# A change to a kernel

A Trainium2 kernel in raw Bass. Each change is traced through the code before it is run; then its result is given, and at the end why.

## The inputs

From the reference program:

~~~python
D_MODEL = 1024
BATCH = 1
SEQ = 512
DEPTH = 2
ATT_WIDTH = D_MODEL // 2
ATT_DIM = 64
ATT_HEADS = ATT_WIDTH // ATT_DIM
ATT_KV_HEADS = 2
KV_WIDTH = ATT_KV_HEADS * ATT_DIM
ROPE_DIM = ATT_DIM // 4
ROPE_THETA = 500000.0
CMP_BLOCK = 32
CMP_STRIDE = 16
SEL_BLOCK = 64
SEL_TOPK = 16
WINDOW = 512
Q_BLOCK = 128
FORCE_BONUS = 1.0e4
M_WIDTH = D_MODEL - ATT_WIDTH
M_HEADS = 4
M_DIM = M_WIDTH // M_HEADS
M_CHUNK = 64
M_CONV = 4
D_FF = ((8 * D_MODEL // 3 + 127) // 128) * 128
FFN_CONV = 3
RMS_EPS = 1e-6
IN_SIZES = (ATT_WIDTH, KV_WIDTH, KV_WIDTH, KV_WIDTH, KV_WIDTH, KV_WIDTH, KV_WIDTH,
            3 * ATT_HEADS, 2 * M_WIDTH, M_WIDTH, 2 * M_HEADS, M_WIDTH)
IN_COLS = sum(IN_SIZES)
kernel_name = 'hybrid_nsa_mlstm_convffn_adaln'
_drawn_inputs = setup_inputs
def setup_inputs(seed: int = 0) -> dict:
    key = jax.random.key(seed)
    ks = jax.random.split(key, 24)
    n = jax.random.normal
    L_ = DEPTH
    x = n(ks[0], (BATCH, SEQ, D_MODEL), jnp.float32)
    c = n(ks[1], (BATCH, D_MODEL), jnp.float32)
    offset = jax.random.randint(ks[2], (BATCH, 1), 0, 4096, dtype=jnp.int32)
    positions = offset + jnp.arange(SEQ, dtype=jnp.int32)[None, :]
    f_bias = jnp.linspace(3.0, 6.0, M_HEADS, dtype=jnp.float32)[None, :] + 0.1 * n(ks[3], (L_, M_HEADS))
    i_bias = 0.1 * n(ks[4], (L_, M_HEADS))
    return {
        'x': x,
        'c': c,
        'positions': positions,
        'norm1_g': 1.0 + 0.05 * n(ks[5], (L_, D_MODEL)),
        'norm2_g': 1.0 + 0.05 * n(ks[6], (L_, D_MODEL)),
        'ada_w': n(ks[7], (L_, D_MODEL, 6 * D_MODEL)) * (0.5 * D_MODEL ** -0.5),
        'ada_b': 0.02 * n(ks[8], (L_, 6 * D_MODEL)),
        'w_in': n(ks[9], (L_, D_MODEL, IN_COLS)) * D_MODEL ** -0.5,
        'cmp_pos': 0.1 * n(ks[10], (L_, 2, CMP_BLOCK, ATT_DIM)),
        'cmp_w1': n(ks[11], (L_, 2, CMP_BLOCK * ATT_DIM, ATT_DIM)) * (CMP_BLOCK * ATT_DIM) ** -0.5,
        'cmp_w2': n(ks[12], (L_, 2, ATT_DIM, ATT_DIM)) * ATT_DIM ** -0.5,
        'att_norm_g': 1.0 + 0.05 * n(ks[13], (L_, ATT_WIDTH)),
        'm_conv_w': n(ks[14], (L_, M_CONV, 2 * M_WIDTH)) * M_CONV ** -0.5,
        'm_conv_b': 0.02 * n(ks[15], (L_, 2 * M_WIDTH)),
        'm_gate_b': jnp.concatenate([i_bias, f_bias], axis=-1),
        'm_norm_g': 1.0 + 0.05 * n(ks[16], (L_, M_WIDTH)),
        'w_out': n(ks[17], (L_, D_MODEL, D_MODEL)) * D_MODEL ** -0.5,
        'ffn_up': n(ks[18], (L_, D_MODEL, 2 * D_FF)) * D_MODEL ** -0.5,
        'ffn_conv_w': n(ks[19], (L_, FFN_CONV, D_FF)) * FFN_CONV ** -0.5,
        'ffn_conv_b': 0.02 * n(ks[20], (L_, D_FF)),
        'ffn_down': n(ks[21], (L_, D_FF, D_MODEL)) * D_FF ** -0.5,
        'final_g': 1.0 + 0.05 * n(ks[22], (D_MODEL,)),
    }
def setup_inputs(seed=0):
    import zlib
    import numpy as np
    out = dict(_drawn_inputs(seed))
    spreads = {}
    factors = {'norm2_g': 2.8, 'att_norm_g': 3.295, 'm_conv_b': 8.0, 'm_norm_g': 3.756, 'ffn_conv_b': 8.0}
    for name, (base, spread) in spreads.items():
        noise = np.random.default_rng([zlib.crc32(name.encode()), seed]).standard_normal(out[name].shape)
        drawn = base * np.exp(spread * noise) if base else spread * noise
        out[name] = __import__('jax').numpy.asarray(drawn.astype(out[name].dtype))
    for name, factor in factors.items():
        out[name] = (out[name] * factor).astype(out[name].dtype)
    return out
~~~

## The kernel

This version passes the check below. Parts that the changes do not touch are left out, as marked.

~~~python
from contextlib import ExitStack
import numpy as np
import concourse.bass as bass
from concourse import mybir
dt = mybir.dt
F32, F32R, BF16 = dt.float32, dt.float32r, dt.bfloat16
ALU = mybir.AluOpType
ACT = mybir.ActivationFunctionType
AX = mybir.AxisListType
P = 128
D = 1024
T = 512
L = 2
KD = D // P
TT = T // P
F = 2816
KF = F // P
NH, DH, NG = 8, 64, 2
R = NH // NG
MH, MD = 4, 128
MC, FC = 4, 3
HALF = 8
CB, CS = 32, 16
# ... lines 24 to 31 left out
PARS = [("ada_b", 48), ("norm1_g", KD), ("norm2_g", KD), ("m_conv_w", 4 * KD), ("cmp_pos", CB),
        ("ffn_conv_b", KF), ("m_conv_b", KD), ("ffn_conv_w", 3 * KF), ("att_norm_g", KD // 2),
        ("m_norm_g", KD // 2)]
AB, N1, N2, MW, CP, FB, MB, FW, MG = (sum(n for _, n in PARS[:i]) for i in range(9))
NPAR = sum(n for _, n in PARS)
U_QKV, U_MV, U_MO, U_MQK, U_OUT, U_UP, U_DOWN, UNITS = 0, 6, 8, 10, 14, 18, 40, 52
SLOT = 2048
RAW, HI = 3, 2
AUNITS = 24
ARING = 4
EARLY = 8
# ... lines 43 to 48 left out
T_BANK = (4, 5, 7, 6)
NW = NH * TT
BH = 2
NB = NH // BH
# ... lines 53 to 59 stand in the diff
    before = [v for v in range(u) if slot_of(v) == slot_of(u)]
    return before[-1] + 1 if before else max(v for v in range(UNITS) if slot_of(v) == slot_of(u)) - UNITS + 1
def build(nc, x, c, positions, norm1_g, norm2_g, ada_w, ada_b, w_in, cmp_pos, cmp_w1, cmp_w2,
# ... lines 63 to 65 left out
    with ctx:
        cursor = [16512]
        def place(name, shape, dtype=F32, at=None):
            size = int(np.prod(shape[1:])) * (2 if dtype == BF16 else 4)
            if at is None:
# ... lines 71 to 87 left out
        asum = place("asum", [P, 2, T], at=hm_at)
# ... lines 89 to 100 left out
        par = place("par", [P, NPAR])
        cact = place("cact", [P, KD])
        mod = place("mod", [P, 48])
        am = place("am", [P, 2, KD])
# ... lines 105 to 109 left out
        a_raw = place("a_raw", [P, 2, SLOT])
# ... lines 111 to 134 left out
        a_slot = [a_raw[:, 0, :], a_raw[:, 1, :], a_mix[:, 0, :], a_mix[:, 1, :]]
# ... lines 136 to 144 left out
        gif = mix.place("gif", [P, TT, NGATE + 2 * MH])
        asum0 = place("asum0", [P, 2, T], at=mixt_at - 8256)
# ... lines 147 to 152 stand in the diff
        pos_i = place("pos_i", [P, TT], dt.int32, at=late + 4096)
        ang = place("ang", [P, TT, HALF], at=late + 4096 + 64)
# ... lines 155 to 182 left out
        psum = ctx.enter_context(nc.psum_tensor("psum", [P, 8, T], F32))
        bank = [psum[:, i, :] for i in range(8)]
        def sem(name):
            return ctx.enter_context(nc.semaphore(name))
# ... lines 187 to 192 stand in the diff
        s_const, s_ang, s_sin = sem("s_const"), sem("s_ang"), sem("s_sin")
        s_prT, s_pall, s_cact, s_xT = sem("s_prT"), sem("s_pall"), sem("s_cact"), sem("s_xT")
        s_hi, s_lo, s_used = sem("s_hi"), sem("s_lo"), sem("s_used")
        s_half = sem("s_half")
        s_aused, s_mod = sem("s_aused"), sem("s_mod")
        s_sqa, s_ss, s_ms, s_rt, s_dg, s_rb = (sem(n) for n in (
            "s_sqa", "s_ss", "s_ms", "s_rt", "s_dg", "s_rb"))
        s_sql = sem("s_sql")
        s_hm, s_hhi, s_hlo = sem("s_hm"), sem("s_hhi"), sem("s_hlo")
        s_proj = sem("s_proj")
        s_qev, s_pev, s_mvev, s_moev = (sem(n) for n in ("s_qev", "s_pev", "s_mvev", "s_moev"))
        s_vone = sem("s_vone")
        s_cv1, s_cv2, s_cv3 = sem("s_cv1"), sem("s_cv2"), sem("s_cv3")
        s_craw = sem("s_craw")
        s_rope = sem("s_rope")
        s_ift, s_ib, s_ln, s_rows, s_col, s_acol = (sem(n) for n in
                                                    ("s_ift", "s_ib", "s_ln", "s_rows", "s_col", "s_acol"))
        s_tp, s_thi, s_tev = sem("s_tp"), sem("s_thi"), sem("s_tev")
        s_hid, s_hids, s_cmp, s_cmpev = sem("s_hid"), sem("s_hids"), sem("s_cmp"), sem("s_cmpev")
        s_cS, s_csub, s_cexp, s_cT, s_cTev, s_cO, s_cev = (sem(n) for n in (
            "s_cS", "s_csub", "s_cexp", "s_cT", "s_cTev", "s_cO", "s_cev"))
        s_gat = sem("s_gat")
        s_S, s_nm, s_ST, s_exp, s_PV = (sem(n) for n in ("s_S", "s_nm", "s_ST", "s_exp", "s_PV"))
        s_nr, s_nrow = sem("s_nr"), sem("s_nrow")
        s_qm0, s_qm = sem("s_qm0"), sem("s_qm")
        s_oev, s_oT = sem("s_oev"), sem("s_oT")
        s_gated, s_comb, s_asq = sem("s_gated"), sem("s_comb"), sem("s_asq")
        s_mS, s_mW, s_mWS = sem("s_mS"), sem("s_mW"), sem("s_mWS")
        s_mO, s_mev = sem("s_mO"), sem("s_mev")
        s_rt2, s_mixa, s_mixm = sem("s_rt2"), sem("s_mixa"), sem("s_mixm")
        s_mT, s_mhi, s_mlo = sem("s_mT"), sem("s_mhi"), sem("s_mlo")
        s_xu = sem("s_xu")
        s_y1, s_y2, s_z, s_fv, s_fhi, s_flo = (sem(n) for n in (
            "s_y1", "s_y2", "s_z", "s_fv", "s_fhi", "s_flo"))
        s_fin, s_yT, s_yev = sem("s_fin"), sem("s_yT"), sem("s_yev")
        block = ctx.enter_context(nc.Block())
        def pair(i):
            return bank[2 * i], bank[2 * i + 1]
# ... lines 231 to 234 left out
        BESIDE, AHEAD = (0, 2, 3, 5, 7, 8, 8, 8, 8), (1, 0, 1, 1, 1, 0, 0, 0)
        def beside(z):
            b, i = z // BW + 1, z % BW
            return range(b * BW + BESIDE[i], b * BW + BESIDE[i + 1]) if b < NB else range(0)
# ... lines 239 to 272 left out
        def _(sp):
            for t in range(TT):
                sp.dma_start(xtok[:, t, :], x[0, t * P:(t + 1) * P, :]).then_inc(s_x, 16)
            sp.dma_start(gate_b[:], m_gate_b.rearrange("l (t h) -> h l t", t=2),
                         allow_slow_non_contiguous=True).then_inc(s_pos, 16)
            sp.wait_ge(s_par, 16 * len(loads))
            for i in range(EARLY):
                sp.dma_start(a_early[i].rearrange("p (k n) -> p k n", k=KD // 2),
                             ada_w.rearrange("l (k p) n -> l p k n", p=P)
                             [0, :, i % 2 * 4:i % 2 * 4 + 4, i // 2 * T:(i // 2 + 1) * T]).then_inc(s_e[i], 16)
            def load(l, u, parts):
                parts = list(parts)
                sp.wait_ge(s_used, l * UNITS + slot_need(u) + CREDIT)
                for dst, src in parts:
                    sp.dma_start(dst, src).then_inc(s_w[slot_of(u)], 16)
            def slot(u, k, n):
                return w_raw[:, slot_of(u), 0:k * n].rearrange("p (k n) -> p k n", k=k)
            def load_rows(l, u, w, col, n):
                half = (u % 2) * 4
                src = w.rearrange("l (k p) n -> l p k n", p=P)
                for i in range(2):
                    yield (slot(u, 4, n)[:, 2 * i:2 * i + 2, :],
                           src[l, :, half + 2 * i:half + 2 * i + 2, col:col + n])
            def load_cols(l, u, w, col, k0, k1):
                src = w.rearrange("l (k p) n -> l p k n", p=P)
                mid = (k1 - k0) // 2
                for a, b in ((0, mid), (mid, k1 - k0)):
                    yield slot(u, k1 - k0, 256)[:, a:b, :], src[l, :, k0 + a:k0 + b, col:col + 256]
# ... lines 301 to 314 stand in the diff
                elif u < 6:
                    half = (u % 2) * 4
                    src = w_in.rearrange("l (k p) n -> l p k n", p=P)
                    dst = slot(u, 4, 288)
                    load(l, u, [(dst[:, :, 0:280], src[l, :, half:half + 4, 1024:1304]),
                                (dst[:, :, 280:288], src[l, :, half:half + 4, C_IF:C_IF + 8])])
                elif u < U_MQK:
                    load(l, u, load_rows(l, u, w_in, C_MV if u < U_MO else C_MO, 512))
                else:
                    load(l, u, load_cols(l, u, w_in, C_MQK + (u - U_MQK) * 256, 0, KD))
            def load_up(l, u, j):
                src = ffn_up.rearrange("l (k p) n -> l p k n", p=P)
                dst = w_raw[:, slot_of(u), :].rearrange("p (k n) -> p k n", k=KD)
# ... lines 328 to 359 stand in the diff
                             otok[:, :, c8 * P:(c8 + 1) * P]).then_inc(s_out, 16)
            sp.wait_ge(s_out, 16 * KD)
        @block.gpsimd
        def _(pool):
# ... lines 364 to 416 left out
            for l in range(L):
# ... lines 418 to 433 left out
                for h in range(NH):
# ... lines 435 to 441 left out
                    if h >= 1:
                        pool.wait_ge(s_asq, l * NH + h)
                    g.tensor_tensor(sqb[:], o3, o3, ALU.mult).then_inc(s_comb, 1)
# ... lines 445 to 451 left out
                def hidden_low(l, f):
                    pool.wait_ge(s_fhi, l * KF + f + 1)
# ... lines 454 to 473 left out
        def _(act):
# ... lines 475 to 477 left out
            for i, row, src in sorted(loads, key=lambda x: -x[0]):
                act.dma_start(prow[row:row + src.shape[0], i, :], src).then_inc(s_par, 16)
# ... lines 480 to 491 left out
            def last_squares(first, norm, late=None):
                for i in range(2):
                    act.wait_ge(s_xu, first + KD - 1 + i)
                    if late is not None and i == 0:
                        act.wait_ge(s_ag, late)
                    if i == 0:
                        act.wait_ge(s_ss, norm)
                    s.activation(hm[:, i, :], xT[:, KD - 2 + i, :], ACT.Square).then_inc(s_sql, 1)
            def sqrt_table():
                s.activation(tiny[:], eps[:], ACT.Sqrt)
            def high(l, u, n=SLOT):
                r = slot_of(u)
                before = sum(slot_of(v) == r for v in range(u))
                per = sum(slot_of(v) == r for v in range(UNITS))
                act.wait_ge(s_w[r], l * (32 * per) + 32 * (before + 1))
# ... lines 507 to 518 left out
            def norm_high(chunks, shift, l, u):
                for c8 in range(KD):
# ... lines 521 to 523 left out
                    s.activation(h_hi[:, c8, :], hm[:, c8 % 3, :], ACT.Identity,
                                 bias=mod[:, shift + c8:shift + c8 + 1]).then_inc(s_hhi, 1)
# ... lines 526 to 535 left out
            for l in range(L):
                norm_root(2 * l)
                norm_high(2 * KD * l, 0, l, 1)
                def conv_first(c8):
                    s.activation(mqk[:, c8, :], bank[c8 % 4], ACT.Identity, bias=par[:, MB + c8:MB + c8 + 1],
                                 scale=par[:, MW + 3 * KD + c8:MW + 3 * KD + c8 + 1]).then_inc(s_cv1, 1)
# ... lines 542 to 553 left out
                for u in range(U_OUT):
# ... lines 555 to 566 left out
                    if u == U_MQK + 3:
                        act.wait_ge(s_col, l + 1)
                        cols = bank[6][:, 0:2 * TT * MH].rearrange("p (i t h) -> p i t h", i=2, t=TT)
                        s.activation(acol[:, 0], cols[:, 0], ACT.Copy)
                        s.activation(acol[:, 1], cols[:, 1], ACT.Exp, scale=-1.0).then_inc(s_acol, 1)
# ... lines 572 to 615 left out
                def evacuate(h):
                    act.wait_ge(s_PV, l * NW + TT * h + TT)
# ... lines 618 to 620 left out
                for z in range(NW):
# ... lines 622 to 631 left out
                    act.wait_ge(s_ST, l * NW + z + 1)
                    if z >= 2:
                        act.wait_ge(s_PV, l * NW + z - 1)
# ... lines 635 to 637 left out
                def mixer_high(c8):
                    act.wait_ge(s_mT, l * KD + c8 + 1)
                    s.activation(h_hi[:, c8, :], bank[c8 % 4], ACT.Copy,
                                 scale=par[:, MG + c8:MG + c8 + 1]).then_inc(s_mhi, 1)
                for h in range(MH + 1):
                    if h < MH:
                        for j in range(TT):
                            z = h * TT + j
                            n = (TT - j) * P
                            act.wait_ge(s_mS, l * 16 + z + 1)
                            if z >= 3:
                                act.wait_ge(s_mWS, l * 16 + z - 2)
                            s.activation(mw[:, z % 3, 0:n], pair(z % 3)[1][:, 0:n], ACT.Exp,
                                         bias=acol[:, 0, j, h:h + 1]).then_inc(s_mW, 1)
                    if h == 1:
                        act.wait_ge(s_asq, l * NH + NH)
# ... lines 654 to 667 left out
                for c8 in range(KD // 2, KD):
                    mixer_high(c8)
# ... lines 670 to 676 stand in the diff
                    unit_used(act, l, U_UP + f)
                    a_ps = pair(f % 3)[0]
                    s.activation(fy[:, f % 2, :], a_ps, ACT.Identity, bias=par[:, FB + f:FB + f + 1],
                                 scale=par[:, FW + 2 * KF + f:FW + 2 * KF + f + 1]).then_inc(s_y1, 1)
                    act.wait_ge(s_y2, l * KF + f + 1)
                    s.activation(fy[:, f % 2, :], fy[:, f % 2, :], ACT.Silu).then_inc(s_z, 1)
                    act.wait_ge(s_fv, l * KF + f + 1 + CREDIT)
                    s.activation(hid_hi[:, f, :], ft[:, f % 2, :], ACT.Copy).then_inc(s_fhi, 1)
                for f in range(KF):
                    high(l, U_UP + 2 + f, n=width(U_UP + 2 + f))
                    hidden_step(l, f)
                for u in range(U_DOWN + 2, UNITS):
                    high(l, u, n=width(u))
# ... lines 690 to 696 stand in the diff
                s.activation(otok[:, :, c8 * P:(c8 + 1) * P],
                             bank[c8 % 4].rearrange("p (t n) -> p t n", t=TT), ACT.Copy).then_inc(s_yev, 1)
        @block.vector
        def _(dve):
# ... lines 701 to 710 left out
            v.tensor_tensor(ang[:], posf[:].unsqueeze(2).broadcast_to([P, TT, HALF]),
                            invf[:].unsqueeze(1).broadcast_to([P, TT, HALF]), ALU.mult)
            dve.drain()
            MAGIC = 12582912.0
            v.tensor_scalar(angn[:], ang[:], float(1 / (2 * np.pi)), MAGIC, ALU.mult, ALU.add)
            dve.drain()
            v.tensor_scalar(angn[:], angn[:], MAGIC, None, ALU.subtract)
            for step in (C1, C2, C3):
                dve.drain()
                v.scalar_tensor_tensor(out=ang[:], in0=angn[:], scalar=-step, in1=ang[:], op0=ALU.mult, op1=ALU.add)
# ... lines 721 to 734 left out
            def rstd(n):
                dve.wait_ge(s_ss, n + 1)
                v.tensor_reduce(out=ms[:], in_=bank[7][:, 0:3 * TT].rearrange("p (s t) -> p t s", t=TT),
                                axis=AX.X, op=ALU.add).then_inc(s_ms, 1)
# ... lines 739 to 741 left out
                v.tensor_tensor(diag[:], ident[:].unsqueeze(1).broadcast_to([P, TT, P]),
                                ms[:].unsqueeze(2).broadcast_to([P, TT, P]), ALU.mult).then_inc(s_dg, 1)
                dve.wait_ge(s_rb, n + 1)
            def norm(l, n, chunks, which):
                rstd(n)
                shift = (0, 24)[which]
                for c8 in range(KD + 1):
                    if c8 < KD:
                        if c8 >= 3:
                            dve.wait_ge(s_hlo, chunks + c8 - 2)
                        v.scalar_tensor_tensor(out=hm[:, c8 % 3, :], in0=xT[:, c8, :],
                                               scalar=am[:, which, c8:c8 + 1], in1=bank[7],
                                               op0=ALU.mult, op1=ALU.mult).then_inc(s_hm, 1)
                    if c8 >= 1:
                        b = c8 - 1
                        dve.wait_ge(s_hhi, chunks + b + 1)
                        v.scalar_tensor_tensor(out=h_lo[:, b, :], in0=hm[:, b % 3, :],
# ... lines 759 to 771 stand in the diff
                        unit_used(dve, l, U_OUT + q if gate == 16 else U_DOWN + 3 * q + 2)
                    for e in range(2):
                        c8 = 2 * q + e
                        if c8 == KD - 1:
                            unit_used(dve, l, U_OUT + 3 if gate == 16 else UNITS - 1)
                        ps = (pair((q + 2) % 3) if gate == 16 else pair((q + 1) % 3))[e]
                        v.scalar_tensor_tensor(out=xT[:, c8, :], in0=ps, scalar=mod[:, gate + c8:gate + c8 + 1],
                                               in1=xT[:, c8, :], op0=ALU.mult, op1=ALU.add).then_inc(s_xu, 1)
            def multiply(j, src, sums):
                cols, dst = src.rearrange("p (k n) -> p k n", k=KD // 2), sums[:, j // 2 % 2, :]
                for kk in range(KD // 2):
                    k = j % 2 * (KD // 2) + kk
                    if k == 0:
                        last = v.tensor_scalar(dst, cols[:, kk, :], cact[:, k:k + 1], None, ALU.mult)
                    else:
                        last = v.scalar_tensor_tensor(out=dst, in0=cols[:, kk, :], scalar=cact[:, k:k + 1], in1=dst,
                                                      op0=ALU.mult, op1=ALU.add)
                    if kk == KD // 2 - 1:
                        last.then_inc(s_aused, 1)
                    if k < KD - 1:
# ... lines 792 to 808 stand in the diff
                for name, n in PARS:
                    at0 = l * step_of[name] + where[name]
# ... lines 811 to 821 stand in the diff
                if j % 2 == 0 and j >= 6:
                    dve.wait_ge(s_ag, j // 2 - 1)
                dve.wait_ge(s_e[j], 16)
                multiply(j, a_early[j], asum0)
# ... lines 826 to 843 stand in the diff
                        doubled(J_X, t, ps[:, 0:128])
                        doubled(J_X + 2, t, ps[:, 128:256])
# ... lines 846 to 860 left out
                v.tensor_tensor(rt[:, 0], x1, sinb, ALU.mult)
                v.tensor_tensor(rt[:, 1], x2, sinb, ALU.mult)
                dve.drain()
                v.tensor_tensor(x1, x1, cosb, ALU.mult)
                v.tensor_tensor(x2, x2, cosb, ALU.mult)
                dve.drain()
# ... lines 867 to 884 stand in the diff
                v.tensor_scalar(fb[:], bank[7][0:MH, :], gate_b[:, bass.ds(l, 1), 1:2].rearrange("h a b -> h (a b)"),
                                None, ALU.add)
                dve.drain()
                v.scalar_tensor_tensor(out=fe[:], in0=fb[:], scalar=-1.0, in1=fb[:], op0=ALU.mult, op1=ALU.max)
                dve.drain().then_inc(s_ib, 1)
                for n in range(4):
                    dve.wait_ge(s_tp, l * NJ + n + 1)
                    for half in range(2):
                        p0, p1 = half * DH, (half + 1) * DH
                        src = bank[T_BANK[n]][p0:p1, :].rearrange("p (n c s) -> p n c s", s=2, c=CS // 2)
                        for ab in range(2):
                            col = CP + n // 2 * CS + ab * (CS // 2)
                            last = v.tensor_tensor(
                                xab[p0:p1, n, ab, :].rearrange("p (n c) -> p n c", c=CS // 2), src[:, :, :, half],
                                par[p0:p1, col:col + CS // 2].unsqueeze(1).broadcast_to([DH, NCP, CS // 2]),
                                ALU.add)
# ... lines 901 to 908 left out
                for h in range(NH):
                    dve.wait_ge(s_thi, l * (NJ - 4) + 4 + h + 1)
                    low = qk[DH:P, h, :]
                    v.scalar_tensor_tensor(out=low, in0=bank[T_BANK[h % 4]][DH:P, :], scalar=DH ** -0.5,
                                           in1=low.bitcast(F32), op0=ALU.mult, op1=ALU.subtract).then_inc(s_tev, 1)
# ... lines 914 to 987 left out
                def maxima(w):
                    h, t = w // TT, w % TT
                    b, n = score_bank(w), (t + 1) * P
                    dve.wait_ge(s_S, l * NW + w + 1)
# ... lines 992 to 1007 left out
                def squares(h):
                    dve.wait_ge(s_comb, l * NH + h + 1)
                    v.tensor_reduce(out=ssq[:, :, h], in_=sqb[:], axis=AX.X, op=ALU.add).then_inc(s_asq, 1)
# ... lines 1011 to 1019 left out
                def mixer_low(c8):
                    dve.wait_ge(s_mhi, l * KD + c8 + 1)
                    v.scalar_tensor_tensor(out=h_lo[:, c8, :], in0=bank[c8 % 4],
                                           scalar=par[:, MG + c8:MG + c8 + 1], in1=h_hi[:, c8, :].bitcast(F32),
                                           op0=ALU.mult, op1=ALU.subtract).then_inc(s_mlo, 1)
# ... lines 1025 to 1042 left out
                for h in range(MH):
                    for j in range(TT):
# ... lines 1045 to 1048 left out
                        v.scalar_tensor_tensor(out=mws[:, h % 2, W_OFF[j]:W_OFF[j] + n],
                                               in0=pair(z % 3)[0][:, 0:n], scalar=MSCALE, in1=mw[:, z % 3, 0:n],
                                               op0=ALU.mult, op1=ALU.mult).then_inc(s_mWS, 1)
# ... lines 1052 to 1058 left out
                    if h == 1:
# ... lines 1060 to 1062 left out
                        for t in range(TT):
                            o3 = mixt[:, t, 0:T].rearrange("p (h d) -> p h d", h=NH)
                            last = v.tensor_tensor(o3, o3, ssq2[:, t, 0:NH].unsqueeze(2).broadcast_to([P, NH, DH]),
                                                   ALU.mult)
# ... lines 1067 to 1073 left out
                for h in range(MH):
                    o3 = mixt[:, :, T + h * MD:T + (h + 1) * MD]
                    v.tensor_tensor(o3, o3, ssq2[:, :, NH + h:NH + h + 1].broadcast_to([P, TT, MD]), ALU.mult)\
# ... lines 1077 to 1083 stand in the diff
                    y = fy[:, f % 2, :]
                    dve.wait_ge(s_y1, l * KF + f + 1)
                    v.scalar_tensor_tensor(out=y[:, 1:T], in0=a_ps[:, 0:T - 1],
                                           scalar=par[:, FW + KF + f:FW + KF + f + 1], in1=y[:, 1:T],
                                           op0=ALU.mult, op1=ALU.add)
                    dve.drain()
                    v.scalar_tensor_tensor(out=y[:, 2:T], in0=a_ps[:, 0:T - 2],
                                           scalar=par[:, FW + f:FW + f + 1], in1=y[:, 2:T],
                                           op0=ALU.mult, op1=ALU.add).then_inc(s_y2, 1)
                    dve.wait_ge(s_z, l * KF + f + 1)
                    dve.wait_ge(s_flo, l * KF + f - 1 + CREDIT)
# ... lines 1095 to 1103 stand in the diff
                    dve.wait_ge(s_yT, c8 - 2)
                v.scalar_tensor_tensor(out=hm[:, c8 % 3, :], in0=xT[:, c8, :],
                                       scalar=par_all[:, FROW // P, FROW % P + c8:FROW % P + c8 + 1], in1=bank[7],
                                       op0=ALU.mult, op1=ALU.mult).then_inc(s_fin, 1)
        @block.tensor
        def _(pe):
# ... lines 1110 to 1118 left out
            for c8 in range(KD):
                if c8 >= 6:
                    pe.wait_ge(s_xu, c8 - 5)
                for t in range(TT):
# ... lines 1123 to 1130 stand in the diff
                             start=True, stop=True)
                last.then_inc(s_ag, 1)
# ... lines 1133 to 1192 left out
            def column_unit(u, banks, nk, rhs, first, last, ready=None, between=None):
                for kk in range(nk):
                    if ready is not None:
                        ready(kk)
                    for e in range(2):
                        at = kk * 256 + e * P
                        hi, lo = rhs(kk)
                        ins = three(banks[e], w_hi[:, u % HI, at:at + P], w_lo[:, slot_of(u), at:at + P], hi, lo,
                                    first and kk == 0, last and kk == nk - 1)
                    if kk == nk - 1:
                        ins.then_inc(s_used, 1)
                    if between is not None:
                        between(kk)
# ... lines 1206 to 1218 left out
            def h_of(k):
                return h_hi[:, k, :], h_lo[:, k, :]
            pe.wait_ge(s_cact, 1)
            for i in range(4):
                for k in range(KD):
                    if i == 0 and k % 4 == 0:
                        pe.wait_ge(s_e[k // 4], 16)
                    at = k % 4 * T + i * P
                    last = m(bank[6][:, i:i + 1], a_early[k // 4][:, at:at + P], cact[:, k:k + 1],
                             start=(k == 0), stop=(k == KD - 1))
# ... lines 1229 to 1246 stand in the diff
                def transpose_chunk(n):
                    j = (J_X + n, J_K + n - 4, n - 8, n - 8)[n // 4]
                    if n == 0:
                        pe.wait_ge(s_rope, l + 1)
# ... lines 1251 to 1257 stand in the diff
                        last = nc.tensor.transpose(bank[T_BANK[n % 4]][:, t * P:(t + 1) * P], tok[:, j, t, :],
                                                   ident[:])
# ... lines 1260 to 1316 left out
                def scores(w, after_head=None):
# ... lines 1318 to 1322 left out
                    elif after_head is not None:
                        pe.wait_ge(s_gated, l * NH + after_head + 1)
                    elif w >= BW:
                        if w == BW:
                            pe.wait_ge(s_nrow, l * NB + 1)
                        pe.wait_ge(s_nm, l * NW + w)
                    elif w >= 2:
                        pe.wait_ge(s_nm, l * NW + w - 1)
# ... lines 1331 to 1336 left out
                def max_rows(b):
                    pe.wait_ge(s_nm, l * NW + (b + 1) * BW)
                    for h in range(BH):
                        for t in range(TT):
                            last = m(bank[6 + h][DH:DH + 2, t * P:(t + 1) * P], nmx[:, b, t, h, :], ident[:],
                                     start=True, stop=True)
# ... lines 1343 to 1349 stand in the diff
                def beside_mo2(kk):
                    for n in range(5 + 3 * kk, min(8 + 3 * kk, NJ)):
                        transpose_chunk(n)
                def beside_mqk(i, kk):
# ... lines 1354 to 1359 left out
                    elif i == 1:
# ... lines 1361 to 1365 left out
                    elif i == 2:
# ... lines 1367 to 1393 left out
                def key_scores(z):
# ... lines 1395 to 1405 left out
                    if z >= 2:
                        pe.wait_ge(s_exp, l * NW + z - 1)
# ... lines 1408 to 1414 left out
                    last.then_inc(s_ST, 1)
                def values(z):
                    h, kb = z // TT, z % TT
                    pe.wait_ge(s_exp, l * NW + z + 1)
                    if kb == 0:
                        if h == 0:
                            pe.wait_ge(s_nm, l * NW + BW)
# ... lines 1422 to 1428 left out
                def outputs(h):
                    pe.wait_ge(s_oev, l * NH + h + 1)
                    z = TT * (h + 1)
                    if z < NW and len(beside(z)):
                        pe.wait_ge(s_nm, l * NW + done_beside(z))
# ... lines 1434 to 1445 left out
                for z in range(NW):
                    ahead = AHEAD[z % BW]
# ... lines 1448 to 1459 left out
                def sources(z):
# ... lines 1461 to 1467 left out
                    m(bc[:, 0:P], identb[:], triT[:], start=False, stop=True).then_inc(s_mS, 1)
# ... lines 1469 to 1491 left out
                def mixed_chunk(c8):
                    if c8 >= 4:
                        pe.wait_ge(s_mixm, l * MH + c8 - 3)
# ... lines 1495 to 1502 left out
                for q in range(4):
                    u = U_OUT + q
# ... lines 1505 to 1507 left out
                    def mixed(kk):
                        if kk == KD // 2:
                            for c8 in range(KD // 2, KD):
                                mixed_chunk(c8)
                        pe.wait_ge(s_mlo, l * KD + kk + 1)
# ... lines 1513 to 1519 stand in the diff
                    pe.wait_ge(s_fv, l * KF + f - 2 + CREDIT)
                    for kk in range(KD):
                        if f == 0:
                            pe.wait_ge(s_hhi, l * 2 * KD + KD + kk + 1)
                            for e in range(2):
                                at = kk * 256 + e * P
                                ps = pair(f % 3)[e]
# ... lines 1527 to 1529 left out
                            for e in range(2):
                                at = kk * 256 + e * P
                                last = m(pair(f % 3)[e], w_hi[:, f % HI, at:at + P], h_lo[:, kk, :],
                                         start=False, stop=kk == KD - 1)
                        else:
                            for e in range(2):
                                at = kk * 256 + e * P
                                last = three(pair(f % 3)[e], w_hi[:, f % HI, at:at + P],
                                             w_lo[:, f % RAW, at:at + P], h_hi[:, kk, :], h_lo[:, kk, :],
                                             kk == 0, kk == KD - 1)
# ... lines 1540 to 1550 stand in the diff
                    if d % 3 == 0:
                        if q < 3:
                            pe.wait_ge(s_fv, l * KF + 20 + q + CREDIT)
                        else:
                            pe.wait_ge(s_xu, 2 * KD + 2 * KD * l + 2)
                    def made(kk):
                        pe.wait_ge(s_flo, l * KF + k0 + kk + 1 + CREDIT)
                    def hidden(kk):
                        return hid_hi[:, k0 + kk, :], hid_lo[:, k0 + kk, :]
                    if u == UNITS - 1:
                        last_unit(u, pair((q + 1) % 3), k1 - k0, hidden, False, 2 * l + 2)
                    else:
                        column_unit(u, pair((q + 1) % 3), k1 - k0, hidden, d % 3 == 0, d % 3 == 2,
                                    made if q == 0 else None)
            spread(2 * L)
# ... lines 1566 to 1589 left out
~~~

## The check

Each version is built for the chip and then run in the instruction-level simulator with its race detector on. The run must end, and the outputs must be finite and agree with the reference within bounds. A version can fail by a data race, a semaphore race, a deadlock, NaN or inf, wrong values, a read of memory that it has not written, or a refusal by the build. The simulator fills memory that was never written with NaN and refuses most reads of bytes that still belong to an earlier tile.

## Change 1, to the kernel above

~~~diff
--- before.py
+++ after.py
@@ -53,7 +53,10 @@
 BW = BH * TT
 W_OFF = [0, 512, 896, 1152]
 W_ALL = 1280
-NEXT_AT = {20: 0, 21: 1, 22: 2, 23: 3, 24: 4, 26: 5, 28: 6, 30: 7}
+AIN = 12
+AOUT = 20
+NEXT = 2 * AUNITS - AOUT
+NEXT_LOAD = {n: n + 2 for n in range(1, 22)} | {22: 24, 23: 25, 24: 26, 25: 28, 26: 29, 27: 31}
 def slot_of(u):
     return (u + (u >= U_DOWN)) % RAW
 def slot_need(u):
@@ -147,6 +150,8 @@
         a_mqk = place("a_mqk", [P, 2, SLOT], at=mqk_at)
         a_tok = place("a_tok", [P, 2, SLOT], at=tok_at + 16384)
         a_early = a_slot + [a[:, i, :] for a in (a_mqk, a_tok) for i in range(2)]
+        a_out = [a_tok[:, 0, :], a_tok[:, 1, :], a_raw[:, 0, :], a_mqk[:, 0, :], a_mqk[:, 1, :]]
+        a_half = [a_raw[:, 1, i * 2 * T:(i + 1) * 2 * T] for i in range(2)]
         xtok = place("xtok", [P, TT, D], at=tok_at)
         otok = place("otok", [P, TT, D], at=mixt_at)
         prow = place("prow", [P, 4, P], at=late)
@@ -187,6 +192,8 @@
         s_w = [sem(f"s_w{i}") for i in range(RAW)]
         s_a = [sem(f"s_a{i}") for i in range(ARING)]
         s_e = [sem(f"s_e{i}") for i in range(EARLY)]
+        s_n = [sem(f"s_n{i}") for i in range(2)]
+        s_nused = sem("s_nused")
         s_asum, s_ag = sem("s_asum"), sem("s_ag")
         s_cw = sem("s_cw")
         s_x, s_par, s_pos, s_out = sem("s_x"), sem("s_par"), sem("s_pos"), sem("s_out")
@@ -301,14 +308,31 @@
             def ada_rows(l, j):
                 return ada_w.rearrange("l (k p) n -> l p k n", p=P)[
                     l, :, j % 2 * 4:j % 2 * 4 + 4, j // 2 * T:(j // 2 + 1) * T]
-            def load_ada(l, j):
-                sp.wait_ge(s_aused, l * AUNITS + max(j - ARING + 1, EARLY))
-                sp.dma_start(a_slot[j % ARING].rearrange("p (k n) -> p k n", k=KD // 2), ada_rows(l, j))\
+            def load_ada(j):
+                sp.wait_ge(s_aused, EARLY)
+                sp.dma_start(a_slot[j % ARING].rearrange("p (k n) -> p k n", k=KD // 2), ada_rows(0, j))\
                     .then_inc(s_a[j % ARING], 16)
-            def load_next(l, after, i):
-                sp.wait_ge(s_aused, l * AUNITS + (AUNITS + i))
-                sp.dma_start(a_slot[1].rearrange("p (k n) -> p k n", k=KD // 2), ada_rows(after, i))\
+            def load_out(j):
+                i = j - AIN
+                if i < 2:
+                    sp.wait_ge(s_ST, NW)
+                elif i == 2:
+                    sp.wait_ge(s_asq, NH)
+                elif i < 5:
+                    sp.wait_ge(s_mS, MH * TT)
+                else:
+                    sp.wait_ge(s_aused, j - 5 + 1)
+                sp.dma_start(a_out[i % 5].rearrange("p (k n) -> p k n", k=KD // 2), ada_rows(0, j))\
                     .then_inc(s_e[i], 16)
+            def load_next(n):
+                l, j = divmod(AOUT + n, AUNITS)
+                for i in range(2):
+                    if n == 0:
+                        sp.wait_ge(s_mixm, MH)
+                    else:
+                        sp.wait_ge(s_nused, 2 * (n - 1) + i + 1)
+                    sp.dma_start(a_half[i].rearrange("p (k n) -> p k n", k=2), ada_rows(l, j)[:, 2 * i:2 * i + 2, :])\
+                        .then_inc(s_n[i], 16)
             def load_w_in(l, u):
                 if u < 4:
                     load(l, u, load_rows(l, u, w_in, (u // 2) * 512, 512))
@@ -328,32 +352,39 @@
                 load(l, u, [(dst[:, :, 0:P], src[l, :, :, j * P:(j + 1) * P]),
                             (dst[:, :, P:2 * P], src[l, :, :, F + j * P:F + (j + 1) * P])])
             for l in range(L):
-                after = L - 1 - l
                 for u in range(RAW):
                     load_w_in(l, u)
-                for j in range(EARLY, EARLY + 2):
-                    load_ada(l, j)
+                for j in range(EARLY, AIN) if l == 0 else ():
+                    load_ada(j)
                 for i in range(2):
                     sp.dma_start(w1[:, i, :, :], cmp_w1.rearrange("l i (c p) j -> l p i c j", p=P)[l, :, i])\
                         .then_inc(s_cw, 16)
                 for u in range(RAW, U_OUT):
                     load_w_in(l, u)
-                    for j in {3: range(10, 14), 4: range(14, 18), 5: (18, 19), 6: (20, 21), 8: (22, 23)}.get(u, ()):
-                        load_ada(l, j)
                     if u == 11:
-                        sp.wait_ge(s_aused, l * AUNITS + AUNITS)
+                        sp.wait_ge(s_aused, AIN if l == 0 else 2 * AUNITS)
                         sp.dma_start(w2[:], cmp_w2.rearrange("l i j d -> l j i d")[l]).then_inc(s_cw, 16)
                 for u in range(U_OUT, U_UP):
+                    if l == 0 and u == U_OUT + 3:
+                        for j in range(AIN, AIN + 6):
+                            load_out(j)
                     load(l, u, load_cols(l, u, w_out, (u - U_OUT) * 256, 0, KD))
+                    if l == 0 and u == U_OUT + 3:
+                        for j in range(AIN + 6, AOUT):
+                            load_out(j)
+                def beside(step):
+                    if l == 0 and step == 0:
+                        load_next(0)
+                    for n in range(1, NEXT):
+                        if l == 0 and NEXT_LOAD[n] == step:
+                            load_next(n)
                 for j in range(KF):
                     load_up(l, U_UP + j, j)
-                    if j in NEXT_AT:
-                        load_next(l, after, NEXT_AT[j])
+                    beside(j)
                 for d in range(UNITS - U_DOWN):
                     u = U_DOWN + d
                     load(l, u, load_cols(l, u, ffn_down, (d // 3) * 256, *DOWN_K[d % 3]))
-                    if KF + d in NEXT_AT:
-                        load_next(l, after, NEXT_AT[KF + d])
+                    beside(KF + d)
             for c8 in range(KD):
                 sp.wait_ge(s_yev, c8 + 1)
                 sp.dma_start(out[0].rearrange("(t p) n -> p t n", p=P)[:, :, c8 * P:(c8 + 1) * P],
@@ -670,7 +701,7 @@
                 for u in (16, 17, 18):
                     high(l, u)
                 sqrt_table()
-                last_squares(KD + 2 * KD * l, 2 * l + 1)
+                last_squares(KD + 2 * KD * l, 2 * l + 1, AOUT // 2 if l == 0 else None)
                 norm_root(2 * l + 1)
                 norm_high(2 * KD * l + KD, 24, l, 19)
                 def hidden_step(l, f):
@@ -690,7 +721,7 @@
                 if l + 1 < L:
                     high(l + 1, 0)
                 sqrt_table()
-                last_squares(2 * KD + 2 * KD * l, 2 * l + 2, l * (AUNITS // 2) + (AUNITS + EARLY) // 2)
+                last_squares(2 * KD + 2 * KD * l, 2 * l + 2, AUNITS if l == 0 else None)
             norm_root(2 * L)
             for c8 in range(KD):
                 act.wait_ge(s_yT, c8 + 1)
@@ -759,13 +790,10 @@
                                                scalar=mod[:, shift + b:shift + b + 1],
                                                in1=h_hi[:, b, :].bitcast(F32),
                                                op0=ALU.add, op1=ALU.subtract).then_inc(s_hlo, 1)
-            def x_update(l, gate, ada=None, ahead=None):
+            def x_update(l, gate, before=None):
                 for q in range(4):
-                    if q == 3 and ahead is not None:
-                        ahead()
-                    for i in (4, 5) if q == 0 else (5 + q,) if q < 3 else ():
-                        if ada is not None:
-                            ada(l, AUNITS + i)
+                    if before is not None:
+                        before(q)
                     if q == 3:
                         dve.wait_ge(s_half, 2 * l + (1 if gate == 16 else 2))
                     else:
@@ -792,17 +820,37 @@
                         dve.drain()
                     else:
                         dve.drain().then_inc(s_asum, 1)
-            def ada(l, j):
-                if j % 2 == 0:
+            def ada(unit):
+                g, half = divmod(unit, 2)
+                if half == 0:
                     dve.drain()
-                    dve.wait_ge(s_ag, l * (AUNITS // 2) + j // 2 - 1)
-                if j < AUNITS:
-                    dve.wait_ge(s_a[j % ARING],
-                                l * (16 * (AUNITS - EARLY) // ARING) + 16 * ((j - EARLY) // ARING + 1))
-                    multiply(j, a_slot[j % ARING], asum)
+                    dve.wait_ge(s_ag, g - 1)
+                if unit < AIN:
+                    dve.wait_ge(s_a[unit % ARING], 16)
+                    src = a_slot[unit % ARING]
+                elif unit < AOUT:
+                    dve.wait_ge(s_e[unit - AIN], 32)
+                    src = a_out[(unit - AIN) % 5]
                 else:
-                    dve.wait_ge(s_e[j - AUNITS], 16 * l + 32)
-                    multiply(j, a_slot[1], asum)
+                    src = a_raw[:, 1, :]
+                cols, acc = src.rearrange("p (k n) -> p k n", k=KD // 2), bank[7]
+                for kk in range(KD // 2):
+                    if unit >= AOUT and kk % 2 == 0:
+                        dve.wait_ge(s_n[kk // 2], 16 * (unit - AOUT + 1))
+                    k = half * (KD // 2) + kk
+                    if k == 0:
+                        last = v.tensor_scalar(acc, cols[:, kk, :], cact[:, k:k + 1], None, ALU.mult)
+                    else:
+                        last = v.scalar_tensor_tensor(out=acc if k < KD - 1 else asum[:, g % 2, :], in0=cols[:, kk, :],
+                                                      scalar=cact[:, k:k + 1], in1=acc, op0=ALU.mult, op1=ALU.add)
+                    if unit >= AOUT and kk % 2:
+                        last.then_inc(s_nused, 1)
+                    if kk == KD // 2 - 1:
+                        dve.drain().then_inc(s_aused, 1)
+                    if k < KD - 1:
+                        dve.drain()
+                    else:
+                        dve.drain().then_inc(s_asum, 1)
             def parameters(l):
                 flat = par_all[:].rearrange("p a b -> p (a b)")
                 at = 0
@@ -811,11 +859,16 @@
                     v.tensor_copy(par[:, at:at + n], flat[:, at0:at0 + n])
                     at += n
                 dve.drain()
-                dve.wait_ge(s_ag, l * (AUNITS // 2) + EARLY // 2)
-                v.tensor_tensor(mod[:, 0:16], bank[6][:, 0:16], par[:, AB:AB + 16], ALU.add)
-                dve.drain()
-                v.scalar_tensor_tensor(out=am[:, 0, :], in0=mod[:, 8:16], scalar=1.0, in1=par[:, N1:N1 + KD],
-                                       op0=ALU.add, op1=ALU.mult)
+            def modulation(n, c0, c1):
+                dve.wait_ge(s_ag, n)
+                v.tensor_tensor(mod[:, c0:c1], bank[6][:, c0:c1], par[:, AB + c0:AB + c1], ALU.add)
+                dve.drain()
+                if c0 < 16 <= c1:
+                    v.scalar_tensor_tensor(out=am[:, 0, :], in0=mod[:, 8:16], scalar=1.0, in1=par[:, N1:N1 + KD],
+                                           op0=ALU.add, op1=ALU.mult)
+                if c0 < 40 <= c1:
+                    v.scalar_tensor_tensor(out=am[:, 1, :], in0=mod[:, 32:40], scalar=1.0, in1=par[:, N2:N2 + KD],
+                                           op0=ALU.add, op1=ALU.mult)
                 dve.drain().then_inc(s_mod, 1)
             dve.wait_ge(s_cact, 1)
             for j in range(2, EARLY):
@@ -826,18 +879,18 @@
             for l in range(L):
                 if l == 0:
                     parameters(0)
+                    modulation(EARLY // 2, 0, 16)
                 norm(l, 2 * l, 2 * KD * l, 0)
+                if l == 1:
+                    modulation(AUNITS, 40, 48)
                 def doubled(j, t, src):
                     return v.tensor_copy(tok[:, j:j + NG, t, :].rearrange("p g (s d) -> p g s d", s=2),
                                          src.rearrange("p (g s d) -> p g s d", g=NG, s=1)
                                          .broadcast_to([P, NG, 2, DH]))
-                for j in range(EARLY, 16):
-                    ada(l, j)
+                for unit in range(EARLY, AIN) if l == 0 else ():
+                    ada(unit)
                 for i in range(TT, 3 * TT):
                     group, t = i // TT, i % TT
-                    if i == 2 * TT:
-                        for j in range(16, 18):
-                            ada(l, j)
                     projected(dve, l, group, t)
                     ps = bank[i % PB]
                     if group == 1:
@@ -867,18 +920,12 @@
                 v.tensor_tensor(x1, x1, rt[:, 1], ALU.subtract)
                 v.tensor_tensor(x2, x2, rt[:, 0], ALU.add)
                 dve.drain().then_inc(s_rope, 1)
-                for j in range(18, AUNITS):
-                    ada(l, j)
-                dve.wait_ge(s_ag, l * (AUNITS // 2) + AUNITS // 2)
-                v.tensor_tensor(mod[:, 16:48], bank[6][:, 16:48], par[:, AB + 16:AB + 48], ALU.add)
+                if l == 0:
+                    modulation(AIN // 2, 16, 24)
                 v.memset(hidk[:], 0.0)
                 v.memset(arow[:].bitcast(F32), 0.0)
                 v.memset(hidv[:], 0.0)
                 v.memset(vcmp[:], 0.0)
-                dve.drain()
-                v.scalar_tensor_tensor(out=am[:, 1, :], in0=mod[:, 32:40], scalar=1.0, in1=par[:, N2:N2 + KD],
-                                       op0=ALU.add, op1=ALU.mult)
-                dve.drain().then_inc(s_mod, 1)
                 dve.wait_ge(s_ift, l + 1)
                 v.tensor_scalar(ib[:], bank[5][0:MH, :], gate_b[:, bass.ds(l, 1), 0:1].rearrange("h a b -> h (a b)"),
                                 None, ALU.add)
@@ -1077,7 +1124,12 @@
                         .then_inc(s_mixm, 1)
                 for c8 in range(KD // 2, KD):
                     mixer_low(c8)
-                x_update(l, 16)
+                def before_out(q):
+                    for unit in (range(12, 15), range(15, 18), range(18, AOUT), ())[q]:
+                        ada(unit)
+                    if q == 3:
+                        modulation(AOUT // 2, 24, 40)
+                x_update(l, 16, before_out if l == 0 else None)
                 norm(l, 2 * l + 1, 2 * KD * l + KD, 1)
                 def hidden_step(l, f):
                     a_ps, v_ps = pair(f % 3)
@@ -1095,9 +1147,18 @@
                     v.tensor_tensor(ft[:, f % 2, :], v_ps, y, ALU.mult).then_inc(s_fv, 1)
                 for f in range(KF):
                     hidden_step(l, f)
-                    if f >= KF - 4:
-                        ada(l, AUNITS + f - KF + 4)
-                x_update(l, 40, ada, (lambda: parameters(l + 1)) if l + 1 < L else None)
+                    if l == 0:
+                        ada(AOUT + f)
+                        if f == 6:
+                            modulation(AUNITS // 2, 40, 48)
+                def before_down(q):
+                    if q == 0:
+                        parameters(1)
+                    if q == 2:
+                        modulation(AUNITS // 2 + 10, 0, 40)
+                    for n in ((22, 23), (24, 25), (26, 27), ())[q]:
+                        ada(AOUT + n)
+                x_update(l, 40, before_down if l == 0 else None)
             rstd(2 * L)
             for c8 in range(KD):
                 if c8 >= 3:
@@ -1123,8 +1184,10 @@
                     last = nc.tensor.transpose(bank[c8 % 6][:, t * P:(t + 1) * P],
                                                xtok[:, t, c8 * P:(c8 + 1) * P], ident[:])
                 last.then_inc(s_xT, 1)
-            def ada_sums(l, g, src=asum):
-                pe.wait_ge(s_asum, l * (AUNITS // 2) + g + 1)
+            def ada_sums(g, src=asum):
+                pe.wait_ge(s_asum, g + 1)
+                if g in (AUNITS // 2, AUNITS - 2):
+                    pe.wait_ge(s_mod, 4 if g == AUNITS // 2 else 5)
                 for i in range(4):
                     at = 4 * (g % (AUNITS // 2)) + i
                     last = m(bank[6][:, at:at + 1], src[:, g % 2, i * P:(i + 1) * P], ones[:, 0:1],
@@ -1229,18 +1292,18 @@
             last.then_inc(s_ag, 1)
             pe.drain().then_inc(s_aused, 2)
             pe.drain().then_inc(s_asum, 1)
-            ada_sums(0, 1, asum0)
+            ada_sums(1, asum0)
             sum_squares(0)
             for g in range(2, EARLY // 2):
-                ada_sums(0, g, asum0)
+                ada_sums(g, asum0)
             for l in range(L):
                 spread(2 * l)
-                ada_at_step = {(1, 3): 4, (2, 1): 5, (2, 3): 6, (3, 1): 7, (5, 3): 8, (7, 1): 9, (7, 3): 10,
-                               (8, 0): 11}
+                ada_at_step = {(1, 3): 4, (2, 1): 5, (U_OUT + 1, 1): 6, (U_OUT + 1, 6): 7, (U_OUT + 2, 3): 8,
+                               (U_OUT + 2, 7): 9} if l == 0 else {}
                 def beside_ada(u):
                     def between(kk):
                         if (u, kk) in ada_at_step:
-                            ada_sums(l, ada_at_step[u, kk])
+                            ada_sums(ada_at_step[u, kk])
                     return between
                 for u in range(U_MV):
                     token_unit(l, u, 512 if u < 4 else 288, beside_ada(u))
@@ -1251,7 +1314,7 @@
                     elif n in (1, 2):
                         pe.wait_ge(s_ib, l + 1)
                     elif n == 3:
-                        pe.wait_ge(s_mod, l * 2 + 2)
+                        pe.wait_ge(s_mod, 2 if l == 0 else 6)
                     else:
                         pe.wait_ge(s_tev, l * NJ + n - 3)
                     for t in range(TT):
@@ -1343,7 +1406,6 @@
                     last.then_inc(s_nr, 1)
                 def beside_mo1(kk):
                     if kk == 0:
-                        ada_sums(l, ada_at_step[U_MO, 0])
                         gate_rows()
                     for n in ((0,), (), (1, 2), (3, 4))[kk]:
                         transpose_chunk(n)
@@ -1513,7 +1575,7 @@
                     if q == 3:
                         last_unit(u, pair((q + 2) % 3), KD, h_of, True, 2 * l + 1)
                     else:
-                        column_unit(u, pair((q + 2) % 3), KD, h_of, True, True, mixed if q == 0 else None)
+                        column_unit(u, pair((q + 2) % 3), KD, h_of, True, True, mixed if q == 0 else None, beside_ada(u))
                 spread(2 * l + 1)
                 def up(l, f):
                     pe.wait_ge(s_lo, l * UNITS + U_UP + f + 1)
@@ -1540,11 +1602,11 @@
                     last.then_inc(s_used, 1)
                 for f in range(KF):
                     up(l, f)
-                    if f == KF - 1:
-                        ada_sums(l, AUNITS // 2)
+                    if l == 0 and f % 2 and f >= 3:
+                        ada_sums(AOUT // 2 + (f - 3) // 2)
                 for d in range(UNITS - U_DOWN):
-                    if d in (2, 5, 8):
-                        ada_sums(l, AUNITS // 2 + {2: 1, 5: 2, 8: 3}[d])
+                    if l == 0 and d in (1, 4, 7, 10):
+                        ada_sums(AUNITS - 4 + (d - 1) // 3)
                     u, q = U_DOWN + d, d // 3
                     k0, k1 = DOWN_K[d % 3]
                     pe.wait_ge(s_lo, l * UNITS + u + 1)
~~~

### Trace

1. Hunks in order.
- Constants: `AIN=12`, `AOUT=20`, `NEXT=28`, `NEXT_LOAD`.
- Views: `a_out` (a_tok 0/1, a_raw 0, a_mqk 0/1) and `a_half` (two halves of a_raw 1).
- Semaphores: `s_n[0..1]` and `s_nused`.
- SP: `load_ada` for units 8..11, `load_out` for 12..19, `load_next` for 20..47; w2 wait on `s_aused`; new `beside(step)`.
- ACT: `last_squares` late values 10 and 24.
- DVE: `x_update` hook; `ada(unit)` accumulating in bank 7; `modulation` split from `parameters`; calls in layer 0 only.
- PE: `ada_sums(g)` into bank 6 with two `s_mod` waits, new steps, `s_mod` wait 2/6 for transpose 3, `beside_ada` on column units.

2. Names and shapes. `a_raw[:, 1, i*2*T:(i+1)*2*T]` is 1024 floats, viewed k=2 by 512. `ada_rows(l, j)[:, 2*i:2*i+2, :]` is [P, 2, 512]. `divmod(20+n, 24)` gives (0,20) for n=0, (1,0) for n=4 and (1,23) for n=27, so layer 1's 24 units are complete. SP's local `beside(step)` lives in SP's function and leaves the PE helper of that name alone. The views place no new bytes. About 115 semaphores are named, under the 256 on the core, of which some are reserved.

3. Are the operands of `ada` legal? `in0=cols[:, kk, :]` is SBUF, `in1=acc` is bank 7 and `out` is bank 7 or asum. That is one PSUM tensor input, and the PSUM write is fp32, as the Trainium skill's PSUM page requires. k=0 is a `tensor_scalar` that writes all 512 columns before any read. A `dve.drain()` follows every step, so read-after-write is covered.

4. Bank 7 at units 8..11. They follow `norm(0)`, whose reads of bank 7 are on DVE. Could PE write bank 7 meanwhile? `gate_rows` runs at U_MO, after the group-2 projections that DVE takes after ada(11). Transpose n=2 (bank 7) waits on `s_ib`, which DVE raises later still. No overlap shows.

5. Bank 7 at units 12..19. `before_out(0)` follows every `mixer_low`. The next visible PE use is the square sums of norm 1. Chunk 0 is updated before unit 15, so an early sum would collide. PE's unit 16 runs `ada_sums(9)` at kk=7 and waits for `s_asum` 10, raised after ada(19) is drained. `last_unit` comes after unit 16. Its lines are left out, but it is later in PE order, so the collision is ruled out there.

6. Bank 7 in the FFN. The FFN pairs use banks 0 to 5. `ada(20+f)` runs from f=0, after norm's reads. The last unit, 47, is in `before_down(2)`; PE's `ada_sums(23)` at d=10 waits for `s_asum` 24, and `last_unit` is d=11. Ordered.

7. Deadlock in the out projection?
- SP issues `load_out(12..17)` before weight unit 17. `load_out(17)` waits `s_aused` 13, which is ada(12) in `before_out(0)`. That needs units up to 13, the mixer and the first half of unit 14, not unit 17.
- ada(12) (g=6) waits `s_ag` 5; ada(14) waits 6, from `ada_sums(5)` at step (2,1).
- ada(16) waits 7, from `ada_sums(6)` in PE unit 15 at kk=1, which needs only ada(13).
- `ada_sums(7)` at kk=6 needs ada(15), which follows the q=0 update and so unit 14. ada(18) needs `s_ag` 8. Unit 16's sums need ada(17) and ada(19), the latter after the q=1 update, which uses unit 15.
- `load_out(18)` and `load_out(19)` wait `s_aused` 14 and 15; both are met within `before_out(0)`.

The chain advances.

8. `s_e[i]` goes 16 early, then 32; `ada` waits 32. Each index is used once in 12..19. Buffer reuse: i=5 waits 13 (unit 12 read a_tok 0), i=6 waits 14, i=7 waits 15. Right. `s_a[unit%4]` receives 16 once each for units 8..11, and the wait is 16.

9. The `load_next` ring. For n, half i waits `s_nused >= 2n-1+i`. `ada` increments at kk=1 and kk=3, twice per unit, so half 0 waits exactly for kk=1 of unit n-1. The read waits `16*(n+1)` and no later DMA can be in flight into the same half, so full counts are unambiguous. First trip: n=0 waits `s_mixm` 4 and the read waits 16. Middle: n=10, step 12, waits 19 and 20. Last: n=27, step 31 (d=9), waits 53 and 54, from unit 46.

10. Does the FFN stall? At f=4, unit 24 (g=12) waits `s_ag` 11, from `ada_sums(10)` after PE's f=3. In general even f needs sums at f-1, which PE reaches because `up` waits only for `s_fv` of f-3. SP's step n+2 waits on ada of f=n-1, whose weights are already loaded. Down phase: n=25 at d=6 waits unit 44, in `before_down(1)`, after d=2; unit 44 waits `s_ag` 21, from d=1. n=27 at d=9 waits unit 46, after d=5, with `s_ag` 22 from d=4. No cycle.

11. `s_mod` counts: 1 (cols 0..16), 2 (16..24), 3 (24..40), 4 (40..48 at f=6), 5 (layer 1, 0..40), 6 (layer 1, 40..48).
- g=12 overwrites columns 0..3 of bank 6 at f=7, after waiting for 4, which DVE reaches at f=6 with `s_ag` 12 from f=5.
- g=22 waits for 5; that modulation waits `s_ag` 22, from sums(21) at d=4, and sits in `before_down(2)` after d=5. PE waits at d=7, so it is met.
- Do the other reads of bank 6 collide? Count 1's read is before sums(4), which needs ada(9). Count 3's is before sums(10), which needs ada(21). Count 2 and 6 reads are before transpose 3, which waits 2 or 6.

12. Are bank 6 columns kept? Columns 24..39 now appear after attention, in the out projection, and are read at q=3. Layer 0's 40..47 come from g=10, 11 and are read at f=6. `start=True` clears bits, not data. Layer 1's 40..47 wait through norm 2, which uses bank 7.

13. `par` and `mod` overwritten early? `parameters(1)` runs at `before_down(0)`. ACT's last visible layer-0 reads of `par` are in `s_y1` of f=21, which DVE has awaited. Layer 1's modulation writes only 0..40, while the update still reads `mod[40:48]`. That slice changes after norm 2, past the update. ACT's `norm_high` follows `s_hm`, raised after the new `mod`; its own wait lines are left out.

14. asum shares hm. Out-projection sums sit in hm[0:2] until `ada_sums(9)`; ACT's `last_squares` waits `s_ag` 10 before writing it. For norm 2 it waits 24. Norm writes hm later. In the FFN, hm's ACT readers ended with the awaited `s_hhi`.

15. Overlays. a_mqk is loaded after `s_mS` 16, with the sources of all matrices done. a_tok after `s_ST` 32, a_raw 0 after `s_asq` 8, a_raw 1 after `s_mixm` 4. Exact neighbours there are in left-out lines and cannot be closed fully. w2 waits 12, then 48: the total is 8+4+8+28=48, so both are reachable. Removed waits before layer 1's w1 load: weight unit 1 still waits for unit 51, late enough for compression.

16. Weighing. No printed line gives a fault. The riskiest new access is bank 7 as accumulator during the out projection, closed by `ada_sums(9)` waiting on `s_asum` 10 before `last_unit`. The residual risk is the early a_tok and a_raw loads over buffers whose users are not printed. The forecast is a pass.

Verdict before the run: it passes the check (chance of passing: 82 in 100).

### Result

The version passed the check. It also gave the right result on a Trainium2 chip.

## Why change 1 passed

A near version failed with a data race:

~~~text
PsumBankConflict: PSUM bank conflict (core 0): DVE READ(psum) and the earlier PE WRITE(psum) both use PSUM bank 6, partitions 0-31, and nothing orders them: the earlier instruction is PE instruction #2156 and engine DVE is only synchronized with PE instructions through #2104.
Prior Instruction I-7245 :  PE Matmult out=[dt.float32@psum_set+3075:[[4096, 128], [1, 1]]] in=[dt.float32@ones_67_set:[[128, 128], [1, 1]], dt.float32@asum_61_set+384:[[1024, 128], [1, 128]]] start_tensor_calc=True stop_tensor_calc=True tile_size=(128, 128) tile_position=(0, 0)  update:S[s_ag]++1
[cut]
~~~

From that version to this one:

~~~diff
--- before.py
+++ after.py
@@ -1187,4 +1187,6 @@
             def ada_sums(g, src=asum):
                 pe.wait_ge(s_asum, g + 1)
+                if g in (AUNITS // 2, AUNITS - 2):
+                    pe.wait_ge(s_mod, 4 if g == AUNITS // 2 else 5)
                 for i in range(4):
                     at = 4 * (g % (AUNITS // 2)) + i
~~~

The near version broke in PSUM bank 6. PE's `ada_sums` writes column sums there, and DVE's `modulation` reads them.

After the change, layer 1's group 12 starts over at column 0, because `at = 4 * (g % (AUNITS // 2)) + i`. It runs after `up` of f=7 and needs only `s_asum` 13, raised by `ada(25)` at f=5. Layer 0's `modulation(AUNITS // 2, 40, 48)` comes at f=6, after `ada(26)`. It waits for `s_ag` 12, given by group 11. So `s_asum` alone lets group 12 write while DVE reads columns 40 to 47.

The near version's message fits. `psum_set+3075` is 6*512+3, and `asum_61_set+384` is slot 0, i=3, which gives g=12 for the PE write. The message does not name the line of the DVE read, but the printed waits leave only that modulation: the read of columns 24 to 39 comes before `ada(25)`, and the later modulations wait for `s_ag` 22 or 24, past group 12.

The added `pe.wait_ge(s_mod, 4 ...)` orders them, because `s_mod` 4 follows the drain after the read. The wait for 5 does the same for group 22, which rewrites columns 40 to 43, against `modulation(AUNITS // 2 + 10, 0, 40)`; that second case alone is not run.

The rule is from the PSUM page: engines must be kept apart by bank and quadrant, and disjoint columns do not help. The message's bank 6, partitions 0-31 agrees.

The trace in hindsight. Step 11 decided it: it has g=12 wait for `s_mod` 4 and g=22 for 5, each reachable. Step 16 ranks bank 7 as the riskiest access, while the near run shows the exposed place was bank 6.

Step 1 is false in "calls in layer 0 only": `if l == 1: modulation(AUNITS, 40, 48)` is called in layer 1, as step 11's own count 6 says. Step 10 is false in "`up` waits only for `s_fv` of f-3": `up` first waits on `s_lo` for its weight unit.

Step 15 rested on left-out users of the a_tok, a_raw and a_mqk bytes, and steps 5 and 13 partly on left-out lines (`last_unit`, ACT's waits in `norm_high`). For the simulator the pass settles these. The correct chip run shows no harm there, without proving each order.

To carry over. When a change lets a producer run on into the next layer's sums in the same PSUM bank, check that each engine reading the old columns is awaited before the first new write, even where the columns differ.
